# A change to a kernel

A Trainium2 kernel in raw Bass. Each change is traced through the code before it is run; then its result is given, and at the end why.

## The inputs

From the reference program:

~~~python
D_MODEL = 1024
BATCH = 1
SEQ = 256
DEPTH = 2
HEAD_DIM = 64
ROPE_DIM = HEAD_DIM // 4
ROPE_THETA = 500000.0
NORM_EPS = 1e-6
Q_BLOCK = 128
SCALE = HEAD_DIM ** -0.5
NEG = -1e30
FORCE = 1e9
NSA_HEADS = 5
CMP_BLOCK = 32
CMP_STRIDE = 16
CMP_HIDDEN = 128
SLC_BLOCK = 64
SLC_TOPN = 16
WIN = 512
DSA_HEADS = 5
IDX_HEADS = 8
IDX_DIM = 32
IDX_ROPE_DIM = IDX_DIM // 4
DSA_TOPK_MAX = 256
DIL_PAIRS = ((128, 1), (512, 4), (2048, 16))
DIL_HEADS_PER_GROUP = 2
DIL_HEADS = len(DIL_PAIRS) * DIL_HEADS_PER_GROUP
DIL_KEYS = DIL_PAIRS[0][0] // DIL_PAIRS[0][1] + 1
D_MIX = (NSA_HEADS + DSA_HEADS + DIL_HEADS) * HEAD_DIM
D_FF = 2816
CONV_WIDTH = 3
IN_SPLITS = (
    NSA_HEADS * HEAD_DIM,
    HEAD_DIM, HEAD_DIM,
    HEAD_DIM, HEAD_DIM,
    HEAD_DIM, HEAD_DIM,
    3 * NSA_HEADS,
    DSA_HEADS * HEAD_DIM, HEAD_DIM, HEAD_DIM,
    IDX_HEADS * IDX_DIM, IDX_DIM, IDX_HEADS,
    DIL_HEADS * HEAD_DIM, DIL_HEADS * HEAD_DIM, DIL_HEADS * HEAD_DIM,
)
DEPTH_2 = 1
def setup_inputs(seed=0):
    out = dict(first_inputs(seed))
    for name, value in second_inputs(seed + 1).items():
        if name != "x":
            out[name + "_2"] = value
    return out
def setup_inputs(seed=0):
    import zlib
    import numpy as np
    out = dict(_drawn_inputs(seed))
    spreads = {}
    factors = {'cmp_pos': 4.847,
     'conv_b': 3.905,
     'lru_b_a_2': 64.0,
     'lru_b_x_2': 52.181,
     'hgrn_norm_2': 3.982,
     'lru_conv_b_2': 4.097}
    for name, (base, spread) in spreads.items():
        noise = np.random.default_rng([zlib.crc32(name.encode()), seed]).standard_normal(out[name].shape)
        drawn = base * np.exp(spread * noise) if base else spread * noise
        out[name] = jnp.asarray(drawn.astype(out[name].dtype))
    for name, factor in factors.items():
        out[name] = (out[name] * factor).astype(out[name].dtype)
    return out
~~~

## The kernel

This version passes the check below. Parts that the changes do not touch are left out, as marked.

~~~python
from contextlib import ExitStack
from itertools import zip_longest
import numpy as np
import concourse.bass as bass
from concourse import mybir
F32 = mybir.dt.float32
F32R = mybir.dt.float32r
BF16 = mybir.dt.bfloat16
ALU = mybir.AluOpType
ACT = mybir.ActivationFunctionType
AX = mybir.AxisListType
D = 1024
L = 256
# ... lines 14 to 17 left out
RAW = 4
# ... lines 19 to 93 left out
        self.owner.prev = (self.sem, self.n)
# ... lines 95 to 104 left out
        self.e, self.counting, self.seen, self.prev = e, counting, {}, None
    def wait_ge(self, sem, value):
        if self.seen.get(sem.name, 0) < value:
            self.e.wait_ge(sem, value)
            self.seen[sem.name] = value
# ... lines 110 to 114 left out
def program(nc, wst, prm, msk, prm2, gains, lvl, xt, x, out):
    ctx = ExitStack()
    with ctx:
# ... lines 118 to 126 left out
        raw = sb("raw", [128, RAW, CH])
        whi = sb("whi", [128, SPL, CH], F32R)
        wlo = sb("wlo", [128, SPL, CH], F32R)
        X = sb("X", [128, 2, D])
        xn_at = nc.sbuf_base
        XN = sb("XN", [128, 2, D])
        hb2 = sb("hb2", [128, 8, 2, L], F32R)
        hh, hl = hb2[:, :, 0, :], hb2[:, :, 1, :]
        gh = sb("gh", [128, 2, 2, L], F32R)
        gl = sb("gl", [128, 2, 2, L], F32R)
# ... lines 137 to 152 left out
        th = sb("th", [128, 2, L])
        lv = sb("lv", [128, 8, 128], mybir.dt.uint16)
        PB = [ctx.enter_context(nc.psum_tensor(f"pb{i}", [128, 512], F32)) for i in range(8)]
# ... lines 156 to 219 left out
        XN2 = [XN[:, i // 2, 512 * (i % 2):512 * (i % 2) + 512].rearrange("p (f q) -> p f q", f=2) for i in range(4)]
# ... lines 221 to 225 left out
        scaled = XN[:, :, :].rearrange("p t (k q) -> p (t k) q", q=L)
        gain_sq = XN[:, 0, :]
# ... lines 228 to 231 left out
        odd_high = again("odd_high", fast_at, 2048, F32R)
        sums_at = [again(f"sums{i}", fast_at + 8192 + 6144 * i, 1536, F32) for i in range(2)]
        shared_high = again("shared_high", fast_at + 20480, 1536, F32R)
        shared_low = again("shared_low", fast_at + 26624, 1536, F32R)
        odd_low = again("odd_low", fast_at + 32768, 2048, F32R)
        token_sums = again("token_sums", fast_at + 40960, 512, F32)
# ... lines 238 to 245 stand in the diff
                    (0, 1): sums_at[1][:, 1024:1536]}
        def merged_at(b):
            if b >= 2:
                return hh[:, 2 * b:2 * b + 2, :], hl[:, 2 * b:2 * b + 2, :]
            return (mg[:, 0, :, :], mg[:, 1, :, :]) if b else (gh[:, 0, :, :], gl[:, 0, :, :])
        def mixed_at(b):
            if b < 2:
                return gh[:, b, :, :], gl[:, b, :, :]
# ... lines 254 to 263 left out
        def branch_bank(n, half, t):
            return t + (2 if n else 2 * half)
        MERGEB = ((4, 5), (0, 1))
        TQ, SQ, VQ, GQ, DQ = (Queue() for _ in range(5))
# ... lines 268 to 286 stand in the diff
        s_raw = [sem(f"s_raw{i}") for i in range(RAW)]
        s_xt = [sem("s_xt0"), sem("s_xt1")]
        s_x, s_ident = sem("s_x"), sem("s_ident")
        s_prm, s_msk, s_out, s_prm2, s_lvl, s_gb = (sem(n) for n in ("s_prm", "s_msk", "s_out", "s_prm2", "s_lvl", "s_gb"))
        s_t1, s_b22, s_q3 = ([sem(f"{n}{i}") for i in range(2)] for n in ("s_t1", "s_b22", "s_q3"))
        def landing(sems, j):
            return sems[j % 2], 16 * (j // 2 + 1)
# ... lines 294 to 297 left out
        nth = {m: n for n, m in enumerate(order)}
        def landed(m):
            return s_raw[m % RAW], 16 * (m // RAW + 1)
        def on_pool(m):
# ... lines 302 to 306 left out
            if name == "gate":
                n = BRANCHES.index(j)
# ... lines 309 to 319 left out
            return plan[m][1] < 2 and plan[m][2] == "in" and plan[m][3] == 5
        def stacked(m):
            return whi[:, split_slot(m), 0:1024].rearrange("p (k i c) -> p k i c", k=8, i=2)
        ups = [tile_at[2, "up", j, 0] for j in range(16)]
# ... lines 324 to 329 stand in the diff
            if m == downs[15]:
                return split_slot(ups[14])
            if m in downs:
                return ODD_SLOT if downs.index(m) % 2 else nth[last_out] % SPL
            return nth[m] % SPL
        def slot_before(m):
            if m in ups[2:]:
                return ups[ups.index(m) - 2]
            if m == downs[15]:
                return ups[14]
            if m in downs:
                return downs[downs.index(m) - 2] if downs.index(m) > 1 else last_out
# ... lines 342 to 346 left out
        def parts(m):
            if split_slot(m) == ODD_SLOT:
                return odd_high, odd_low
            return whi[:, split_slot(m), :], wlo[:, split_slot(m), :]
# ... lines 351 to 455 left out
        def tensor_program(e):
# ... lines 457 to 461 left out
            def weights_ready(m):
                q.wait_ge(*hi[m])
                for low in lows(m):
                    q.wait_ge(*low)
# ... lines 466 to 489 left out
            def tokens_half(m, t, bank, k0, first, last, ready, high_first=None, between=None,
                            source=lambda k: (hh[:, k, :], hl[:, k, :]), ks=(0, 1, 2, 3)):
                wh, wl = (w.rearrange("p (k c) -> p k c", k=4) for w in parts(m))
# ... lines 493 to 496 left out
                for k in ks:
                    high, low = source(k0 + k)
# ... lines 499 to 513 left out
            def very_first(m, banks, ready):
                wh, wl = (w.rearrange("p (k c) -> p k c", k=4) for w in parts(m))
# ... lines 516 to 530 left out
            def weights_high_first(m, banks, k0, pieces, ready):
                wh, wl = (w.rearrange("p (k c) -> p k c", k=4) for w in parts(m))
# ... lines 533 to 548 left out
            def features(m, bank, j, k0, k1, ready):
                wh, wl = (w.rearrange("p (k c) -> p k c", k=8) for w in parts(m))
# ... lines 551 to 562 left out
            def features_high_first(m, bank, ready, high):
                wh, wl = (w.rearrange("p (k c) -> p k c", k=8) for w in parts(m))
# ... lines 565 to 578 left out
            def wide_features(m, bank, j, k0, k1, ready):
                wh, wl = (w.rearrange("p (k c) -> p k c", k=8) for w in parts(m))
# ... lines 581 to 595 left out
            def wide_by_k(m, banks, ready, high):
                behind = 2
                wh, wl = (w.rearrange("p (k c) -> p k c", k=8) for w in parts(m))
# ... lines 599 to 613 left out
            def wide(m, banks, ready):
                wh, wl = (w.rearrange("p (k c) -> p k c", k=8) for w in parts(m))
# ... lines 616 to 624 left out
                for s, b in blocks:
                    for k in range(8):
                        e.matmul(b[:, 0:L], wl[:, k, s], hh[:, k, :], start=False, stop=False)
                for j, (s, b) in enumerate(blocks):
                    mm = e.matmul(b[:, :], wh[:, 7, s], hb2[:, 7, :, :].rearrange("p i q -> p (i q)"), start=False, stop=True)
                    mm.then_inc(*(used(m) if j else half_used(m)))
            def narrow_block(j, i):
                m = ups[j]
                wh, wl = (w.rearrange("p (k c) -> p k c", k=8) for w in parts(m))
                s, b = slice(128 * i, 128 * i + 128), up_half(j, i)
                q.wait_ge(*hi[m])
                bank_free(up_bank(j, i))
                for k in range(8):
                    e.matmul(b, wh[:, k, s], hh[:, k, :], start=k == 0, stop=False)
                    e.matmul(b, wh[:, k, s], hl[:, k, :], start=False, stop=False)
                q.wait_ge(*lo_of(m)[m])
# ... lines 641 to 646 stand in the diff
                sh, sl = (w.rearrange("p (k c) -> p k c", k=3) for w in sums_parts(j))
                ah, al = (g[:, j % 2, :, :].rearrange("p f (t q) -> p t f q", t=2) for g in (gh, gl))
                th_, tl_ = (g[j % 2].rearrange("p (i q) -> p i q", i=4) for g in (tokens_high, tokens_low))
                pair = {1: (ah[:, 0, 0, :], al[:, 0, 0, :], wh[:, 0, :], wl[:, 0, :]),
                        2: (ah[:, 0, 1, :], al[:, 0, 1, :], wh[:, 1, :], wl[:, 1, :]),
                        5: (th_[:, 1, :], tl_[:, 1, :], wh[:, 2, :], wl[:, 2, :]),
                        3: (th_[:, 3, :], tl_[:, 3, :], wh[:, 3, :], wl[:, 3, :]),
                        4: (ah[:, 1, 1, :], al[:, 1, 1, :], sh[:, 0, :], sl[:, 0, :]),
                        6: (th_[:, 2, :], tl_[:, 2, :], sh[:, 1, :], sl[:, 1, :]),
                        7: (th_[:, 0, :], tl_[:, 0, :], sh[:, 2, :], sl[:, 2, :])}
                for n in names:
                    if n in (1, 2, 3, 5):
                        weights_ready(m)
                    else:
                        q.wait_ge(*sums_lo[j])
                    if n in (1, 2, 4):
                        q.wait_ge(*gl_done[m])
                    else:
                        q.wait_ge(*tokens_lo[j])
                    b = PRODUCTB[n]
                    if j == 0:
                        bank_free(b)
# ... lines 669 to 676 stand in the diff
                    elif n == 7:
                        mm.then_inc(*sums_used(j))
            def down(m, j, last):
                wh, wl = (w.rearrange("p (k c) -> p k c", k=2) for w in parts(m))
                weights_ready(m)
                q.wait_ge(*gl_done[m])
# ... lines 683 to 685 left out
                for t in range(2):
                    s = slice(128 * t, 128 * t + 128)
                    for k in range(2):
                        ah, al = gh[:, j % 2, k, s], gl[:, j % 2, k, s]
                        for n in range(2):
                            o = PB[DOWNB[t, n]][:, :]
                            c = slice(512 * n, 512 * n + 512)
                            e.matmul(o, ah, wh[:, k, c], start=j == 0 and k == 0, stop=False)
                            e.matmul(o, ah, wl[:, k, c], start=False, stop=False)
                            mm = e.matmul(o, al, wh[:, k, c], start=False, stop=last and k == 1)
                    mm.then_inc(*(used(m) if t else half_used(m)))
            def down_quarter(l, t, n):
                j = LAST_DOWN[l]
                m = tile_at[l, "down", j, 0]
                wh, wl = (w.rearrange("p (k c) -> p k c", k=2) for w in parts(m))
                weights_ready(m)
                q.wait_ge(*gl_done[m])
# ... lines 703 to 710 left out
            def spread_scales(n, bank):
# ... lines 712 to 717 left out
                mm.then_inc(*spread(l))
                free[bank] = dve[l, "spread"]
            def layer(l):
# ... lines 721 to 767 left out
                first = tile_at[l, "in", 0, 0]
# ... lines 769 to 796 left out
                a0, u0 = tile_at[l, "up", 0, 0], tile_at[l, "up", 11, 0]
# ... lines 798 to 809 left out
                        wide(tile_at[l, "up", j, 0], (0, 1), n2)
                        wide(tile_at[l, "up", 11 + j, 0], (2, 3), n2)
# ... lines 812 to 1038 left out
            def second_block():
# ... lines 1040 to 1052 left out
                first = tile_at[2, "in", 4, 0]
# ... lines 1054 to 1060 left out
                def level_products(i):
# ... lines 1062 to 1071 left out
                    mm.then_inc(*mm_level(i, 1))
                    free[b] = picked[i, 1]
                def products(i):
# ... lines 1075 to 1077 left out
                    for f in range(2):
# ... lines 1079 to 1084 left out
                        mm.then_inc(*mm_level(i, f))
                        free[b] = picked[i, f]
                def chunks_between():
                    q.wait_ge(*level_w["between"])
                    for f in range(2):
                        bank_free(4 + f)
                        e.matmul(PB[4 + f][:, 0:256].rearrange("p (h q) -> p h q", h=2), W[1][:, f, 0:128],
                                 Z[0][:, :, f, 128:256], start=True, stop=True).then_inc(*mm_small("between", f))
                        free[4 + f] = act["between", f]
                def scan_values():
                    for t in range(2):
# ... lines 1096 to 1106 left out
                        mm.then_inc(*mm_small("scan", t))
                        free[4 + t] = dve["scan out", t]
                def scan_turned():
# ... lines 1110 to 1116 left out
                    mm.then_inc(*mm_small("scan turned"))
# ... lines 1118 to 1126 left out
                for i, name in enumerate(("wa", "wx")):
# ... lines 1128 to 1132 left out
                    mm.then_inc(*mm_small(name))
# ... lines 1134 to 1137 left out
                def pool_mixed():
# ... lines 1139 to 1143 left out
                    mm.then_inc(*mm_small("pool"))
# ... lines 1145 to 1152 left out
                def branch(n, half):
                    m = branch_tile(n, half)
                    c = 0 if n else 1024 * half
                    wh, wl = (w[:, c:c + 1024].rearrange("p (k c) -> p k c", k=2) for w in parts(m))
                    weights_ready(m)
                    q.wait_ge(*gl_done["y", n])
# ... lines 1159 to 1168 left out
                def merged_turned(half):
                    for t in range(2):
                        q.wait_ge(*b_used[3, half, t, "sum"])
                        for i in range(4):
# ... lines 1173 to 1176 left out
                            if t and i % 2:
                                mm.then_inc(*mm_small("merged", 2 * half + i // 2))
# ... lines 1179 to 1199 left out
                for (t, n), b in DOWNB.items():
                    free[b] = b_used["post1", t, n]
# ... lines 1202 to 1207 left out
                wide_by_k(ups[0], (0, 1), lp, [hh_done[("lp", 2), "column", k] for k in range(8)])
                for i in range(2):
                    free[up_bank(0, i)] = ff_low[2, 0, i]
                for j in range(1, 16):
                    narrow_block(j, 0)
                    free[up_bank(j, 0)] = ff_low[2, j, 0]
                    if j > 1:
                        quarter_products(j - 2, 4, 6, 7)
# ... lines 1216 to 1223 stand in the diff
        def scalar_program(e):
            q = SQ
            def split(m):
                if m is None:
                    return
                w = plan[m][5]
                q.wait_ge(*landed(m))
                if slot_before(m) is not None:
                    q.wait_ge(*used[slot_before(m)])
                if is_last(m):
                    e.activation(stacked(m)[:, :, 0, :], raw[:, m % RAW, 0:w].rearrange("p (k c) -> p k c", k=8),
                                 ACT.Copy).then_inc(*hi(m))
                elif in_halves(m):
                    for c, done in ((0, hi("half", m)), (CH // 2, hi(m))):
                        s = slice(c, c + CH // 2)
                        e.activation(whi[:, split_slot(m), s], raw[:, m % RAW, s], ACT.Copy).then_inc(*done)
                else:
                    e.activation(parts(m)[0][:, 0:w], raw[:, m % RAW, 0:w], ACT.Copy).then_inc(*hi(m))
# ... lines 1242 to 1268 left out
            def layer(l):
# ... lines 1270 to 1362 left out
                for j in range(11):
                    ahead(l, "up", j, 0)
                    for i in range(2):
                        q.wait_ge(*(used if i else half_used)[tile_at[l, "up", j, 0]])
                        if j:
                            q.wait_ge(*ff_conv[l, j - 1])
                        e.activation(ua[:, i, :], PB[i][:, L:2 * L], ACT.Copy).then_inc(*ff_low(l, j, i))
                    ahead(l, "up", 11 + j, 0)
                    if j:
                        q.wait_ge(*gl_done[tile_at[l, "down", j - 1, 0]])
# ... lines 1373 to 1380 left out
                        q.wait_ge(*(used if i else half_used)[tile_at[l, "up", 11 + j, 0]])
# ... lines 1382 to 1505 left out
            def second_block():
# ... lines 1507 to 1526 left out
                def scan_branch():
# ... lines 1528 to 1578 left out
                    for f in range(2):
                        q.wait_ge(*mm_small["between", f])
                        e.activation(sc[:, f, :], PB[4 + f][:, 0:256], ACT.Copy).then_inc(*act("between", f))
                    yield
                    for t in range(2):
                        q.wait_ge(*mm_small["scan", t])
                        q.wait_ge(*b_used[1, 1, 1, "sum"])
# ... lines 1586 to 1588 left out
                    q.wait_ge(*mm_small["scan turned"])
# ... lines 1590 to 1606 left out
                e.activation(th[:, :, :], halves(1), ACT.Square).then_inc(*act("gelu in"))
                ahead(2, "in", 2, 0)
                q.wait_ge(*dve["gelu in"])
                e.activation(th[:, :, :], th[:, :, :], ACT.Tanh, scale=float(np.sqrt(2.0 / np.pi))).then_inc(*act("gelu"))
# ... lines 1611 to 1613 left out
                for i, (dst, name) in enumerate(((T_r, "wa"), (T_i, "wx"))):
                    q.wait_ge(*mm_small[name])
# ... lines 1616 to 1638 left out
                def merged_high(half):
                    for b in (2 * half, 2 * half + 1):
                        q.wait_ge(*mm_small["merged", b])
# ... lines 1642 to 1644 left out
                for n, k in enumerate(BRANCHES):
                    for half in range(2):
                        for qq in gates_of(n == 0, half):
# ... lines 1648 to 1654 left out
                            if n == 0 and qq == 0:
                                q.wait_ge(*mm_small["pool"])
# ... lines 1657 to 1665 left out
                            for t in range(2) if qq % 2 else ():
                                q.wait_ge(*(used if t else half_used)[tile_at[2, "gate", k, qq]])
                                if n >= 2:
                                    q.wait_ge(*(b_used[0, qq // 2, t] if n == 2 else b_used[1, qq // 2, t, "sum"]))
# ... lines 1670 to 1692 left out
                def evict(j, i):
                    q.wait_ge(*(used if i or not j else half_used)[ups[j]])
# ... lines 1695 to 1698 left out
                    e.activation(E[:, 2 * (j % 2) + i, 0:L if j else 2 * L], up_half(j, i),
                                 ACT.Relu if j else ACT.Copy).then_inc(*ff_low(2, j, i))
                def square_up(j):
                    both = E[:, 2 * (j % 2):2 * (j % 2) + 2, 0:L]
                    q.wait_ge(*ff_low[2, j, 1])
                    if j > 1:
                        q.wait_ge(*gl_done[downs[j - 2]])
                        q.wait_ge(*tokens_sum[j - 2])
# ... lines 1707 to 1725 stand in the diff
                square_half(n, 1)
                quarters_high(0)
                for j in range(16):
                    evict(j, 0)
                    if j:
# ... lines 1731 to 1751 stand in the diff
            q.wait_ge(*dve["half"])
            e.activation(nscr[1], half, ACT.Copy).then_inc(*act("first"))
            layer(0)
            layer(1)
            second_block()
        def vector_program(e):
            q = VQ
            def split(m):
                if m is None or on_pool(m):
                    return
                w = plan[m][5]
                q.wait_ge(*hi[m])
                if slot_before(m) is not None:
                    q.wait_ge(*used[slot_before(m)])
                s = slice(CH // 2 if low_shared(m) else 0, w)
                high, low = parts(m)
                e.tensor_tensor(low[:, s], raw[:, m % RAW, s], high[:, s].bitcast(F32), ALU.subtract).then_inc(*lo_v(m))
# ... lines 1769 to 1779 left out
            def low_part(n, b, gain):
                q.wait_ge(*(hh_done[n, "column", 2 * b + 1] if n[0] == "lp" else hh_done[n, b]))
                for i in range(2):
                    k = 2 * b + i
                    e.scalar_tensor_tensor(hl[:, k, :], PB[TURNB[n[0]][b // 2][b % 2]][:, i * L:i * L + L], gain[:, k:k + 1],
                                           hh[:, k, :].bitcast(F32), ALU.mult, ALU.subtract).then_inc(*hl_done(n, k))
# ... lines 1786 to 1788 left out
            def summed(l, j, i, dst):
                if l < 2:
                    q.wait_ge(*ff_low[l, j, i])
                    e.tensor_tensor(dst, PB[i][:, 0:L], dst, ALU.add).then_inc(*ff_sum(l, j, i))
                    return
                q.wait_ge(*(used if i else half_used)[tile_at[l, "up", j, 0]])
                e.tensor_reduce(dst, PB[2 * (j % 2) + i][:, :].rearrange("p (h q) -> p q h", h=2), AX.X,
                                ALU.add).then_inc(*ff_sum(l, j, i))
            def add_out(l, t, n):
                m, xs = tile_at[l, "out", n, 1], X[:, t, 512 * n:512 * n + 512]
                q.wait_ge(*(used if t else half_used)[m])
                e.tensor_tensor(xs, xs, PB[OUTB[t, n]][:, :], ALU.add).then_inc(*x_new(("out", l), t, n))
            def add_down(l, t, n):
# ... lines 1802 to 1804 left out
                e.scalar_tensor_tensor(xs, PB[DOWNB[t, n]][:, :], norm_of["n2", l][:, 6 + t:7 + t], xs, ALU.mult,
                                       ALU.add).then_inc(*x_new(("down", l), t, n))
# ... lines 1807 to 1834 left out
            def layer(l):
# ... lines 1836 to 1887 left out
                def low_laid(b):
                    q.wait_ge(*hh_done[n1, b])
                    for k in (2 * b, 2 * b + 1):
                        e.scalar_tensor_tensor(hl[:, k, :], scaled[:, k, :], par("n10")[:, k:k + 1],
                                               hh[:, k, :].bitcast(F32), ALU.mult, ALU.subtract).then_inc(*hl_done(n1, k))
                def split_quarter(k):
                    s = slice(512 * k, 512 * k + 512)
                    q.wait_ge(*(hi[0] if k == 3 else hi["quarter", k]))
                    e.tensor_tensor(wlo[:, 0, s], raw[:, 0, s], whi[:, 0, s].bitcast(F32),
                                    ALU.subtract).then_inc(*(lo_v(0) if k == 3 else lo_v("quarter", k)))
# ... lines 1898 to 2098 left out
                        e.tensor_copy(spread_r, PB[4][:, 0:L]).then_inc(*dve(l, "spread"))
# ... lines 2100 to 2134 left out
            def attention(l):
# ... lines 2136 to 2195 left out
                def mixed(b):
                    high, low = mixed_at(b)
# ... lines 2198 to 2208 left out
            def post_gain(n, t, c, gain_at):
                q.wait_ge(*squares[n, t, c])
                q.wait_ge(s_gb, gain_at)
                cs = slice(512 * c, 512 * c + 512)
                e.tensor_tensor(XN[:, t, cs], PB[DOWNB[t, c]][:, :], gb[:, cs], ALU.mult).then_inc(*b_used(n, t, c))
            def post_add(n, t):
# ... lines 2215 to 2217 left out
                for c in range(2):
                    cs = slice(512 * c, 512 * c + 512)
# ... lines 2220 to 2224 left out
            def second_block():
# ... lines 2226 to 2261 left out
                e.tensor_copy(spread_r, PB[6][:, 0:L]).then_inc(*dve(2, "spread"))
# ... lines 2263 to 2446 left out
                e.tensor_tensor(s2, s2, xp, ALU.subtract).then_inc(*dve("pool diff"))
# ... lines 2448 to 2469 left out
                def merged_low(half):
                    for b in (2 * half, 2 * half + 1):
                        high, low = merged_at(b)
                        q.wait_ge(*hh_done["merged", b])
                        e.scalar_tensor_tensor(low, halves(MERGEB[half][b % 2]), 0.5, high.bitcast(F32), ALU.mult,
                                               ALU.subtract).then_inc(*b_used("merged", b))
                going = True
                for n, k in enumerate(BRANCHES):
                    for half in range(2):
# ... lines 2479 to 2492 left out
                        if n == 1 and half:
                            q.wait_ge(*dve["lru"])
                            e.scalar_tensor_tensor(th[:, :, :], th[:, :, :], 0.5, T_r, ALU.mult, ALU.mult).then_inc(*dve("lru out"))
                            keep_y(2, th[:, :, :])
                        for t in range(2):
# ... lines 2498 to 2502 left out
                            e.scalar_tensor_tensor(gt if n else ms, gt, 1.0, PB[branch_bank(n, half, t)][:, :], ALU.add,
                                                   ALU.mult).then_inc(*b_used(n, half, t))
                            if not (n or half or t):
                                next(deep)
                            if n:
                                q.wait_ge(*q.prev)
                                e.tensor_tensor(ms, ms, gt, ALU.add).then_inc(*b_used(n, half, t, "sum"))
# ... lines 2510 to 2527 left out
                def input_scale():
                    means(n)
                    for t in range(2):
                        q.wait_ge(*mean_sq[n, t])
                        v = e.scalar_tensor_tensor(zl[:, 6 + t:7 + t], zl[:, 4 + t:5 + t], 1e-6, zl[:, 4 + t:5 + t],
                                                   ALU.mult, ALU.mult)
                    v.then_inc(*dve("lp"))
                def weight_sums(j):
                    r, o = raw[:, downs[j] % RAW, :], sums_at[j % 2]
                    q.wait_ge(*landed(downs[j]))
                    q.wait_ge(*landing(s_t1, j))
                    if j > 1:
                        q.wait_ge(*sums_lo[j - 2])
                    e.tensor_tensor(o[:, 512:1024], r[:, 1536:2048], r[:, 1024:1536], ALU.add).then_inc(*dve())
                    q.wait_ge(*q.prev)
                    e.tensor_tensor(o[:, 0:512], o[:, 512:1024], r[:, 512:1024], ALU.add).then_inc(*summed_w(j))
                def sums_low(j):
                    q.wait_ge(*sums_hi[j])
                    high, low = sums_parts(j)
                    e.tensor_tensor(low, sums_at[j % 2], high.bitcast(F32), ALU.subtract).then_inc(*sums_lo(j))
                def token_blocks(j):
                    z = (cc, th)[j % 2][:, :, :]
                    if j:
                        q.wait_ge(*squared_u[j])
                        q.wait_ge(*tokens_lo[j - 1])
                    else:
                        for i in range(2):
                            q.wait_ge(*ff_low[2, j, i])
                        both = E[:, 0:2, :].rearrange("p f (h q) -> p f h q", h=2)
                        e.tensor_tensor(z, both[:, :, 0, :], both[:, :, 1, :], ALU.add).then_inc(*ff_sum(2, j))
                        q.wait_ge(*ff_sum[2, j])
                        e.scalar_tensor_tensor(z, z, 0.0, z, ALU.max, ALU.mult).then_inc(*ff_glu(2, j))
                        q.wait_ge(*ff_glu[2, j])
                    g = z.rearrange("p f (t q) -> p (f t) q", t=2)
                    ts = token_sums.rearrange("p (i q) -> p i q", i=4)
                    e.tensor_tensor(ts[:, 0:2, :], g[:, 0:2, :], g[:, 1:4:2, :], ALU.subtract).then_inc(*dve())
                    q.wait_ge(*q.prev)
                    e.tensor_tensor(ts[:, 2, :], ts[:, 0, :], g[:, 3, :], ALU.add).then_inc(*dve())
                    q.wait_ge(*q.prev)
                    e.tensor_tensor(ts[:, 3, :], ts[:, 2, :], g[:, 2, :], ALU.subtract).then_inc(*tokens_sum(j))
                def features_low(j):
                    m = downs[j]
                    q.wait_ge(*gh_done[m])
                    e.tensor_tensor(gl[:, j % 2, :, :], (cc, th)[j % 2][:, :, :], gh[:, j % 2, :, :].bitcast(F32),
                                    ALU.subtract).then_inc(*gl_done(m))
# ... lines 2573 to 2632 stand in the diff
            e.memset(kcm, 0.0).then_inc(*dve("kcm"))
            layer(0)
            layer(1)
            second_block()
        def pool_program(e):
            q = GQ
            def split(m):
                if not on_pool(m) and not low_shared(m):
                    return
                w = CH // 2 if low_shared(m) else plan[m][5]
                q.wait_ge(*(hi["half", m] if in_halves(m) else hi[m]))
                if slot_before(m) is not None:
                    q.wait_ge(*used[slot_before(m)])
                for c in range(0, w, PIECE):
                    s = slice(c, c + PIECE)
                    if c == CH // 2 and in_halves(m):
                        q.wait_ge(*hi[m])
                    if is_last(m):
                        k = slice(c // 64, (c + PIECE) // 64)
                        g = e.tensor_tensor(stacked(m)[:, k, 1, :], raw[:, m % RAW, s].rearrange("p (k c) -> p k c", c=64),
                                            stacked(m)[:, k, 0, :].bitcast(F32), ALU.subtract)
                        continue
                    g = e.tensor_tensor(wlo[:, split_slot(m), s], raw[:, m % RAW, s], whi[:, split_slot(m), s].bitcast(F32),
                                        ALU.subtract)
                g.then_inc(*lo_g(m))
            def weight_blocks(j):
                m = downs[j]
                q.wait_ge(*landed(m))
                if j > 1:
                    q.wait_ge(*hi[downs[j - 2]])
                    q.wait_ge(*sums_hi[j - 2])
                e.dma_start(raw[:, m % RAW, 1024:1536], wst[m, :, 0:512], accum_op=ALU.add).then_inc(landing(s_t1, j)[0], 16)
                q.wait_ge(*landing(s_b22, j))
                e.dma_start(sums_at[j % 2][:, 1024:1536], wst[m, :, 1024:1536],
                            accum_op=ALU.add).then_inc(landing(s_q3, j)[0], 16)
            def post_gain(t):
                q.wait_ge(s_gb, 48)
                q.wait_ge(*total[t, 0])
# ... lines 2671 to 2673 left out
                g.then_inc(*gain_g(t))
# ... lines 2675 to 2703 left out
            for zz in (Z[0], rl[:, 0, :]):
                g = e.memset(zz, 0.0)
# ... lines 2706 to 2715 left out
            m = ahead_to(m, 2, "gate", BRANCHES[2], 1)
            q.wait_ge(*mean_sq["scan"])
            e.tensor_tensor(r8, ss8, half, ALU.pow).then_inc(*powed("scan"))
            m = ahead_to(m, 2, "out", 1, 1)
# ... lines 2720 to 2728 stand in the diff
            q = DQ
            def load_xt(h):
                e.dma_start(XN[:, h, :].rearrange("p (i c) -> p i c", i=2),
                            xt[2 * h:2 * h + 2].rearrange("i p c -> p i c")).then_inc(s_xt[h], 16)
            def load_halves(m):
                quarters = wst[m].rearrange("(i a) (b c) -> i (a b) c", i=4, b=4)
                for h, landing in enumerate((s_half[m], s_raw[m])):
                    e.dma_start(raw[:, m, 1024 * h:1024 * h + 1024].rearrange("p (i c) -> p i c", i=2),
                                quarters[2 * h:2 * h + 2].rearrange("i p c -> p i c")).then_inc(landing, 16)
            def load(m):
                w = plan[m][5]
                if m >= RAW:
                    if is_raw(m - RAW):
                        q.wait_ge(*mm_cmp[m - RAW])
                    else:
                        q.wait_ge(*hi[m - RAW])
                        for low in lows(m - RAW):
                            q.wait_ge(*low)
                e.dma_start(raw[:, m % RAW, 0:w], wst[m, :, 0:w]).then_inc(s_raw[m % RAW], 16)
            e.dma_start(prmt[:, FIRST[0]:FIRST[1]], prm[:, FIRST[0]:FIRST[1]]).then_inc(s_first, 16)
            load_xt(0)
            load_halves(0)
            load_xt(1)
            load_halves(1)
            load(2)
            e.dma_start(X[:, :, :], x[0].rearrange("(t p) c -> p t c", t=2)).then_inc(s_x, 16)
# ... lines 2755 to 2757 left out
            second = tile_at[1, "up", 2, 0]
            outer = tiles_before(tile_at[2, "out", 0, 0])
            ffn = tiles_before(tile_at[2, "up", 0, 0])
            for m in range(RAW, NT):
                if m == RAW:
                    e.dma_start(mskt[:, :, :], msk).then_inc(s_msk, 16)
                if m == tile_at[0, "up", 0, 0]:
                    e.dma_start(gb[:, :], gains[0]).then_inc(s_gb, 16)
                if m == second:
                    q.wait_ge(*x_new[("out", 1), 1, 1])
                    e.dma_start(PQ[:, 0:NPRM2], prm2).then_inc(s_prm2, 16)
                    e.dma_start(lv[:, :, :], lvl).then_inc(s_lvl, 16)
                if m == outer:
                    q.wait_ge(*b_used["merged", 3])
                    e.dma_start(gb[:, :], gains[1]).then_inc(s_gb, 16)
                if m == ffn:
# ... lines 2774 to 2780 stand in the diff
                    else:
                        q.wait_ge(*b_used[3, 1, 1, "sum"])
                    e.dma_start(sums_at[j % 2][:, 1024:1536], wst[m, :, 1536:2048]).then_inc(landing(s_b22, j)[0], 16)
            for t in (1, 0):
                for n in range(2):
                    c = slice(512 * n, 512 * n + 512)
                    q.wait_ge(*x_new["post2", t, n])
                    e.dma_start(out[0, 128 * t:128 * t + 128, c], X[:, t, c]).then_inc(s_out, 16)
# ... lines 2789 to 2946 left out
~~~

## The check

Each version is built for the chip and then run in the instruction-level simulator with its race detector on. The run must end, and the outputs must be finite and agree with the reference within bounds. A version can fail by a data race, a semaphore race, a deadlock, NaN or inf, wrong values, a read of memory that it has not written, or a refusal by the build. The simulator fills memory that was never written with NaN and refuses most reads of bytes that still belong to an earlier tile.

## Change 1, to the kernel above

~~~diff
--- before.py
+++ after.py
@@ -238,8 +238,6 @@
         tokens_high = [again("tokens_high", xn_at, 512, F32R), mg[:, 0, :, :].rearrange("p f q -> p (f q)")]
         tokens_low = [again("tokens_low", xn_at + 2048, 512, F32R), mg[:, 1, :, :].rearrange("p f q -> p (f q)")]
         def sums_parts(j):
-            if j == 15:
-                return odd_high[:, 0:1536], odd_low[:, 0:1536]
             return shared_high, shared_low
         PRODUCTB = {1: 5, 2: 6, 4: 7, 3: 4, 5: 1, 6: 2, 7: 3}
         total_at = {(0, 0): sums_at[0][:, 0:512], (1, 0): sums_at[1][:, 0:512], (1, 1): sums_at[1][:, 512:1024],
@@ -268,19 +266,19 @@
         def signals(owner, names):
             return [Signal(owner, sem(n)) for n in names.split()]
         (warm_mm, half_used, used, turned, mm_qk, mm_idx, mm_cmp, mm_kv, mm_cs, mm_score, mm_pt, mm_val, mm_last, mm_ce,
-         mm_small, mm_level, spread, product, sums_used) = pe_all = signals(
+         mm_small, mm_level, spread, product, sums_used, last_part) = pe_all = signals(
             TQ, "warm_mm half_used used turned mm_qk mm_idx mm_cmp mm_kv mm_cs mm_score mm_pt mm_val mm_last mm_ce "
-                "mm_small mm_level spread product sums_used")
+                "mm_small mm_level spread product sums_used last_part")
         (hi, squares, diag, hh_done, proj0, qk_a, gate_exp, relu, tanh_h, exped, pt_a, last_v, ce_turned, mix_hh, act,
          ff_low, ff_cc, ff_tanh, gh_done, gated, normed_a, sums_hi, tokens_hi, squared_u) = act_all = signals(
             SQ, "hi squares diag hh_done proj0 qk_a gate_exp relu tanh_h exped pt_a last_v ce_turned mix_hh act "
                 "ff_low ff_cc ff_tanh gh_done gated normed_a sums_hi tokens_hi squared_u")
         (lo_v, x_new, mean_sq, hl_done, proj1, roped, qk_v, zeroed, pos_done, scored, cmp_v, maxed, normed, selected,
          mix_hl, pt_v, dve, ff_sum, ff_conv, ff_glu, gl_done, level_w, picked, b_used, divisor, sums_lo, tokens_sum, tokens_lo,
-         total, summed_w) = dve_all = signals(
+         total, summed_w, partial) = dve_all = signals(
             VQ, "lo_v x_new mean_sq hl_done proj1 roped qk_v zeroed pos_done scored cmp_v maxed normed selected "
                 "mix_hl pt_v dve ff_sum ff_conv ff_glu gl_done level_w picked b_used divisor sums_lo tokens_sum "
-                "tokens_lo total summed_w")
+                "tokens_lo total summed_w partial")
         lo_g, powed, zero_g, roped_g, ones_set, pool, gain_g = pool_all = signals(
             GQ, "lo_g powed zero_g roped_g ones_set pool gain_g")
         every = [*pe_all, *act_all, *dve_all, *pool_all]
@@ -324,6 +322,7 @@
         downs = [tile_at[2, "down", j, 0] for j in range(16)]
         last_out = tile_at[2, "out", 1, 1]
         ODD_SLOT = 3
+        EARLY = 3
         def split_slot(m):
             if m in ups:
                 return nth[ups[ups.index(m) % 2]] % SPL
@@ -641,6 +640,19 @@
                 for k in range(8):
                     mm = e.matmul(b, wl[:, k, s], hh[:, k, :], start=False, stop=k == 7)
                 mm.then_inc(*(used(m) if i else half_used(m)))
+            def last_quarter(t, n, bank, bank_read):
+                m = downs[15]
+                wh, wl = (w.rearrange("p (k c) -> p k c", k=4) for w in parts(m))
+                ah, al = (g[:, 1, :, :].rearrange("p f (t q) -> p t f q", t=2) for g in (gh, gl))
+                weights_ready(m)
+                q.wait_ge(*gl_done[m])
+                q.wait_ge(*bank_read)
+                o = PB[bank][:, :]
+                for k in range(2):
+                    e.matmul(o, ah[:, t, k, :], wh[:, 2 * n + k, :], start=k == 0, stop=False)
+                    e.matmul(o, ah[:, t, k, :], wl[:, 2 * n + k, :], start=False, stop=False)
+                    mm = e.matmul(o, al[:, t, k, :], wh[:, 2 * n + k, :], start=False, stop=k == 1)
+                mm.then_inc(*last_part(t, n))
             def quarter_products(j, *names):
                 m = downs[j]
                 wh, wl = (w.rearrange("p (k c) -> p k c", k=4) for w in parts(m))
@@ -669,8 +681,8 @@
                     o, (high, low, w_high, w_low) = PB[b][:, :], pair[n]
                     e.matmul(o, high, w_high, start=j == 0, stop=False)
                     e.matmul(o, high, w_low, start=False, stop=False)
-                    mm = e.matmul(o, low, w_high, start=False, stop=j == 15)
-                    if j == 15:
+                    mm = e.matmul(o, low, w_high, start=False, stop=j == 14)
+                    if j == 14:
                         mm.then_inc(*product(n))
                     elif n == 5:
                         mm.then_inc(*used(m))
@@ -1216,8 +1228,11 @@
                     narrow_block(j, 1)
                     free[up_bank(j, 1)] = ff_low[2, j, 1]
                     quarter_products(j - 1, 1, 2, 3, 5)
-                quarter_products(14, 4, 6, 7)
-                quarter_products(15, 1, 2, 3, 6, 7, 4, 5)
+                quarter_products(14, 6, 7, 4)
+                last_quarter(1, 0, 0, ff_low[2, 15, 1])
+                last_quarter(1, 1, PRODUCTB[1], partial[0, 0])
+                last_quarter(0, 0, PRODUCTB[2], partial[0, 0])
+                last_quarter(0, 1, PRODUCTB[6], partial["up"])
             layer(0)
             layer(1)
             second_block()
@@ -1707,19 +1722,22 @@
                     e.activation((cc, th)[j % 2][:, :, :], both, ACT.Square).then_inc(*squared_u(j))
                 def quarters_high(j):
                     q.wait_ge(*landed(downs[j]))
-                    q.wait_ge(*landing(s_t1, j))
+                    if j < 15:
+                        q.wait_ge(*landing(s_t1, j))
                     q.wait_ge(*used[slot_before(downs[j])])
                     e.activation(parts(downs[j])[0], raw[:, downs[j] % RAW, :], ACT.Copy).then_inc(*hi(downs[j]))
                 def sums_high(j):
                     q.wait_ge(*summed_w[j])
                     q.wait_ge(*landing(s_q3, j))
-                    q.wait_ge(*(used[downs[13]] if j == 15 else sums_used[j - 1] if j else used[last_out]))
+                    q.wait_ge(*(sums_used[j - 1] if j else used[last_out]))
                     e.activation(sums_parts(j)[0], sums_at[j % 2], ACT.Copy).then_inc(*sums_hi(j))
                 def features_high(j):
                     q.wait_ge(*(squared_u[j] if j else ff_glu[2, j]))
                     if j >= 2:
                         q.wait_ge(*sums_used[j - 2])
                     e.activation(gh[:, j % 2, :, :], (cc, th)[j % 2][:, :, :], ACT.Copy).then_inc(*gh_done(downs[j]))
+                    if j == 15:
+                        return
                     q.wait_ge(*tokens_sum[j])
                     e.activation(tokens_high[j % 2], token_sums, ACT.Copy).then_inc(*tokens_hi(j))
                 square_half(n, 0)
@@ -1731,21 +1749,24 @@
                         features_high(j - 1)
                     if j == 15:
                         quarters_high(15)
-                    if j:
+                    if j > 1:
                         sums_high(j - 1)
                     evict(j, 1)
                     if j:
                         square_up(j)
+                    if j == 1:
+                        sums_high(0)
+                    if 0 < j <= EARLY:
+                        quarters_high(j)
                     if j < 14:
                         split(ups[j + 2])
-                    if 0 < j < 15:
+                    if EARLY < j < 15:
                         quarters_high(j)
                 features_high(15)
-                sums_high(15)
                 q.wait_ge(*product[1])
                 q.wait_ge(*squared_u[14])
                 e.activation(E[:, 0, :], PB[PRODUCTB[1]][:, :], ACT.Copy).then_inc(*act("first product"))
-                for i, (t, c) in enumerate(((0, 0), (1, 0), (1, 1), (0, 1))):
+                for i, (t, c) in enumerate(((1, 0), (1, 1), (0, 0), (0, 1))):
                     q.wait_ge(*total[t, c])
                     e.activation((E[:, 2, :], E[:, 3, :], rl[:, 0, :], rl[:, 1, :])[i], total_at[t, c], ACT.Square, scale=1.0 / 32,
                                  accum_out=norm_of["post2"][:, 2 * t + c:2 * t + c + 1]).then_inc(*squares("post2", t, c))
@@ -2573,60 +2594,79 @@
                     q.wait_ge(*tokens_hi[j])
                     e.tensor_tensor(tokens_low[j % 2], token_sums, tokens_high[j % 2].bitcast(F32),
                                     ALU.subtract).then_inc(*tokens_lo(j))
-                weight_sums(0)
                 split(downs[0])
                 for j in range(16):
-                    if j == 1:
-                        input_scale()
-                    if 0 < j < 15:
+                    if j > EARLY and j < 15:
                         split(ups[j + 1])
                     if j > 1:
                         split(downs[j - 1])
                     if j:
                         features_low(j - 1)
+                    if j == 1:
+                        weight_sums(0)
+                    if 0 < j <= EARLY:
+                        split(ups[j + 1])
                     if j == 15:
-                        weight_sums(15)
                         split(downs[15])
                     if j:
                         sums_low(j - 1)
-                    token_blocks(j)
+                    if j < 15:
+                        token_blocks(j)
                     if 0 < j < 15:
                         weight_sums(j)
-                features_low(15)
-                sums_low(15)
+                    if j == 4:
+                        input_scale()
+                q.wait_ge(*gh_done[downs[15]])
+                e.tensor_tensor(gl[:, 1, :, :], th[:, :, :], gh[:, 1, :, :].bitcast(F32), ALU.subtract).then_inc(*gl_done(downs[15]))
                 one, up, upper, side = E[:, 0, :], sums_at[0][:, 512:1024], sums_at[0][:, 1024:1536], E[:, 1, :]
                 def bank(i):
                     q.wait_ge(*product[i])
                     return PB[PRODUCTB[i]][:, :]
-                q.wait_ge(*act["first product"])
-                e.tensor_tensor(total_at[0, 0], one, bank(2), ALU.add).then_inc(*total(0, 0))
-                e.tensor_tensor(up, bank(6), one, ALU.subtract).then_inc(*dve())
-                q.wait_ge(*q.prev)
-                e.tensor_tensor(side, up, bank(3), ALU.subtract).then_inc(*dve("side"))
-                e.tensor_tensor(upper, up, bank(7), ALU.subtract).then_inc(*dve())
-                q.wait_ge(*q.prev)
-                e.tensor_tensor(total_at[1, 0], bank(4), upper, ALU.subtract).then_inc(*total(1, 0))
-                e.tensor_tensor(total_at[1, 1], upper, bank(5), ALU.add).then_inc(*total(1, 1))
-                q.wait_ge(*dve["side"])
-                e.tensor_tensor(total_at[0, 1], side, bank(5), ALU.add).then_inc(*total(0, 1))
                 zz = norm_of["post2"]
-                q.wait_ge(s_gb, 48)
-                for t in (1, 0):
+                def add_part(t, n, bank):
+                    q.wait_ge(*last_part[t, n])
+                    q.wait_ge(*partial[t, n])
+                    e.tensor_tensor(total_at[t, n], PB[bank][:, :], total_at[t, n], ALU.add).then_inc(*total(t, n))
+                def right_gain(t):
+                    q.wait_ge(s_gb, 48)
                     q.wait_ge(*total[t, 1])
                     e.tensor_tensor(XN[:, t, 512:1024], total_at[t, 1], gb[:, 512:1024], ALU.mult).then_inc(*b_used("post2", t, 1))
+                def mean_of(t):
                     for c in range(2):
                         q.wait_ge(*squares["post2", t, c])
                     q.wait_ge(*dve["lp"])
                     e.scalar_tensor_tensor(zz[:, 4 + t:5 + t], zz[:, 2 * t:2 * t + 1], zl[:, 6 + t:7 + t],
                                            zz[:, 2 * t + 1:2 * t + 2], ALU.add, ALU.add).then_inc(*mean_sq("post2", t))
-                for t in (1, 0):
+                def close(t, c):
                     q.wait_ge(*powed["post2", t])
-                    q.wait_ge(*gain_g[t])
-                    q.wait_ge(*b_used["post2", t, 1])
-                    for c in range(2):
-                        cs = slice(512 * c, 512 * c + 512)
-                        e.scalar_tensor_tensor(X[:, t, cs], XN[:, t, cs], zz[:, 6 + t:7 + t], X[:, t, cs], ALU.mult,
-                                               ALU.add).then_inc(*x_new("post2", t, c))
+                    q.wait_ge(*(b_used["post2", t, 1] if c else gain_g[t]))
+                    cs = slice(512 * c, 512 * c + 512)
+                    e.scalar_tensor_tensor(X[:, t, cs], XN[:, t, cs], zz[:, 6 + t:7 + t], X[:, t, cs], ALU.mult,
+                                           ALU.add).then_inc(*x_new("post2", t, c))
+                q.wait_ge(*act["first product"])
+                q.wait_ge(*sums_lo[14])
+                e.tensor_tensor(total_at[0, 0], one, bank(2), ALU.add).then_inc(*partial(0, 0))
+                e.tensor_tensor(up, bank(6), one, ALU.subtract).then_inc(*partial("up"))
+                q.wait_ge(*partial["up"])
+                e.tensor_tensor(upper, up, bank(7), ALU.subtract).then_inc(*dve("upper"))
+                e.tensor_tensor(side, up, bank(3), ALU.subtract).then_inc(*dve("side"))
+                q.wait_ge(*dve["upper"])
+                e.tensor_tensor(total_at[1, 0], bank(4), upper, ALU.subtract).then_inc(*partial(1, 0))
+                e.tensor_tensor(total_at[1, 1], upper, bank(5), ALU.add).then_inc(*partial(1, 1))
+                q.wait_ge(*dve["side"])
+                e.tensor_tensor(total_at[0, 1], side, bank(5), ALU.add).then_inc(*partial(0, 1))
+                add_part(1, 0, 0)
+                add_part(1, 1, PRODUCTB[1])
+                right_gain(1)
+                add_part(0, 0, PRODUCTB[2])
+                mean_of(1)
+                add_part(0, 1, PRODUCTB[6])
+                right_gain(0)
+                close(1, 0)
+                mean_of(0)
+                close(1, 1)
+                close(0, 0)
+                close(0, 1)
             e.memset(PT[:, 0, 256:272], 0.0).then_inc(*zeroed("PT"))
             e.memset(PT[:, 1, :], 0.0).then_inc(*dve("warm"))
             e.memset(half, -0.5).then_inc(*dve("half"))
@@ -2720,9 +2760,9 @@
             q.wait_ge(*mm_small["scan", 1])
             e.memset(PT[:, 1, :], 0.0).then_inc(*zero_g("sums"))
             root("post1")
-            for j in range(16):
+            for j in range(15):
                 weight_blocks(j)
-            for t in range(2):
+            for t in (1, 0):
                 post_gain(t)
             root("post2", (1, 0))
         def sync_program(e):
@@ -2774,7 +2814,7 @@
                     q.wait_ge(*x_new["post1", 1, 1])
                     e.dma_start(gb[:, :], gains[2]).then_inc(s_gb, 16)
                 load(m)
-                if m in downs:
+                if m in downs[:15]:
                     j = downs.index(m)
                     if j > 1:
                         q.wait_ge(*sums_lo[j - 2])
~~~

### Trace

1. The diff, hunk by hunk.
- 238: `sums_parts(15)` loses its `odd_high`/`odd_low` case.
- 268: new signals `last_part` (TensorE) and `partial` (VectorE), two more semaphores.
- 324: `EARLY = 3`.
- 641: new `last_quarter(t, n, bank, bank_read)`; reads `parts(downs[15])` and `gh/gl[:, 1]`, six matmuls into `PB[bank]`.
- 669: the product groups stop, and `product(n)` fires, at j = 14.
- 1216: order 6, 7, 4 at j = 14; four `last_quarter` calls into banks 0, 5, 6, 2.
- 1707: `quarters_high(15)` drops the `s_t1` wait; `features_high(15)` skips tokens.
- 1731: `sums_high(0)` moves behind `square_up(1)`; `quarters_high(1..3)` move before `split`; `sums_high(15)` is removed; squares are reordered.
- 2573: the VectorE loop is reordered, `token_blocks(15)` and `weight_sums(15)` go, and there is a new tail with `partial` and `add_part`.
- 2720: `weight_blocks` runs for 0..14; `post_gain` runs for t = 1, 0.
- 2774: the `s_b22` DMA runs only for `downs[:15]`.

2. The increments in `quarter_products` after the change:
`if j == 14: mm.then_inc(*product(n))`, `elif n == 5: mm.then_inc(*used(m))`, `elif n == 7: mm.then_inc(*sums_used(j))`.
- j = 0..13: `used(downs[j])` and `sums_used(j)` are posted.
- j = 14: only `product(n)` is posted. `used(downs[14])` and `sums_used(14)` are no longer posted. In the passing version they were, and only j = 15 lacked them.
- `last_quarter` posts `last_part` only, so `used(downs[15])` stays unposted, as before.

3. Does anything still wait on `sums_used[14]`?
- `sums_high(j)` waits on `sums_used[j - 1]`. It runs for j = 0 (at loop j = 1) and for j - 1 = 1..14 (loop j = 2..15), so the highest key is 13.
- `features_high(j)` waits on `sums_used[j - 2]`; `features_high(15)` gives 13.
Both keys exist.

4. Does anything wait on `used[downs[14]]`? The printed waits that can take a key in `downs` have the form `used[slot_before(m)]`.
- For `downs[15]`, `slot_before` returns `ups[14]`.
- For other downs it returns `last_out` or `downs[index - 2]`, at most `downs[12]`.
- For `ups[2:]` it returns `ups[index - 2]`.
- `load(m)` waits on `hi` and `lows`, not on `used`.
No printed line asks for the key. The fall-through of `slot_before` (lines 342 to 346) is left out.

5. Values. In `quarter_products`, pair 1 is `ah[:,0,0]` times quarter 0 and pair 2 is `ah[:,0,1]` times quarter 1, and `total_at[0,0]` = P1 + P2. So quarters 0 and 1 are k = 0, 1 of column half 0. `weight_blocks` adds `wst[m,:,0:512]` into `raw[..., 1024:1536]`, which changes quarter 2, and pair 3 uses quarter 3 as loaded. With B12 = quarter 2 and B22 = quarter 3, the sums are:
- s1 = B12+B11 in raw.
- `o[512:1024]` = B22+B12+B11.
- `o[0:512]` adds B21.
- `o[1024:1536]` = B22+B12.
The tokens, with g = (A11, A21, A12, A22), are:
- ts0 = A11−A21.
- ts1 = A21−A22.
- ts2 = A11−A21+A22.
- ts3 = ts2−A12.

6. Test of C12 = P6 − P1 − P3 + P5.
- B11 terms: (A11−A21+A22) − A11 + (A21−A22) = 0.
- B12 terms: (A11−A21+A22) + (A21−A22) = A11.
- B22 terms: ts2 − ts3 = A12.
So C12 = A11·B12 + A12·B22, and quarter index = 2n + k. For `downs[15]` no accumulating DMA runs, so quarter 2 stays B12, and `wh[:, 2 * n + k, :]` with `ah[:, t, k, :]` is the plain product. Shapes are 128×128 by 128×512 in F32R, giving one bank.

7. Counts on `s_t1`, `s_b22` and `s_q3`. j = 0..14 post, and `landing` gives 16·(j//2+1): 128 on parity 0 for j = 14 and 112 on parity 1 for j = 13. `quarters_high(15)` skips its wait and `weight_sums(15)` is gone, so no wait for j = 15 remains.

8. Banks in the tail.
- Bank 0 is opened after `ff_low[2,15,1]`. ScalarE's queue is FIFO and the count covers its earlier evictions. `up_bank` is left out; product banks 1 to 7 leave bank 0 for it.
- Bank 5 was read by ScalarE's "first product" copy. `partial(0,0)` waits on `act["first product"]`, and `last_quarter(1,1)` waits on `partial[0,0]`.
- Bank 6 is read only by the `partial(0,0)` instruction, and `last_quarter(0,0)` waits on it.
- Bank 2 is read only by the `partial("up")` instruction, and `last_quarter(0,1)` waits on it.
- Banks 3, 4, 7 and 1 are not rewritten.
Each first matmul has `start=k == 0` in a bank whose earlier group is closed. Each `add_part` waits on `last_part[t,n]` and has one PSUM input. The Trainium skill's page "PSUM — Partial Sum Buffer" forbids two engines on one bank and quadrant at once; these waits keep them apart.

9. The removed `sums_low(15)` and `weight_sums(15)` carried ordering for `sums_at`.
- `sums_at[0]`: the last reads are `sums_high(14)` and `sums_low(14)`. The new `q.wait_ge(*sums_lo[14])` precedes the write of `total_at[0,0]`, and `sums_lo(14)` itself waited on `sums_hi[14]`.
- `sums_at[1]`: the last read is `sums_low(13)`. Its `sums_lo` count is below that of key 14, so the same wait covers `total_at[1,0]`, `[1,1]` and `[0,1]`. The DMA of j = 13 had landed before `sums_high(13)`.

10. `side = E[:,1,:]` was last read by `square_up(14)`. ScalarE waits on `squared_u[14]` before "first product", on which VectorE waits. The squares into `E[:,2]` and `E[:,3]` follow `square_up(15)` through `total`, `last_part`, `gl_done[downs[15]]`, `gh_done` and `squared_u[15]`. `right_gain(1)` writes `XN[:,1,512:1024]`, outside the token bytes. `post_gain(0)` and `right_gain(0)` write the first 4096 bytes of `XN`, which products 3, 5, 6 and 7 at j = 14 read. Both wait on a `total` that follows `last_part`, and matmuls complete in program order according to the Trainium skill's page "TensorE: Matmul & The Clock Gate".

11. Deadlock in the first trips.
- VectorE order: `split(downs[0])`, `token_blocks(0)`, `features_low(0)`, `weight_sums(0)`, `split(ups[2])`, `sums_low(0)`, `token_blocks(1)`.
- ScalarE order: `quarters_high(0)`, evictions of j = 0, `split(ups[2])`, `evict(1,0)`, `features_high(0)`, `evict(1,1)`, `square_up(1)`, `sums_high(0)`.
- `narrow_block(1,1)` precedes `quarter_products(0,...)` on TensorE and needs no sums. `sums_high(0)` needs `summed_w[0]`, which sits behind `features_low(0)`, already served by `gh_done`.
- `quarters_high(1)` waits on `used[last_out]`. `split(ups[3])` waits on `used[ups[1]]`, already posted.
- j = 2: `split(downs[1])`, `features_low(1)`, then `split(ups[3])`. TensorE first needs that low part in `narrow_block(3,0)`. `quarters_high(2)` needs `used[downs[0]]`, which needs `tokens_lo[0]` and no later work.
No cycle forms.

12. Raw slots and the delayed `weight_sums(0)`. A reload of slot `downs[0] % RAW` waits on `hi` and `lows` of `downs[0]`, and `lo_v(downs[0])` now comes before `weight_sums(0)` reads `raw[:, downs[0] % RAW]`. In the passing version `weight_sums(0)` stood before `split(downs[0])`, so that signal covered it. For j ≥ 1, `weight_sums(j)` still precedes `split(downs[j])`, which runs on trip j + 1. For j = 0 the order is now reversed.

13. Following it through. `load(downs[0] + 4)` waits on `hi[downs[0]]` and `lows(downs[0])`, both posted before trip 0 of the VectorE loop. Other waits on the sync queue, among them:
- After `load(downs[0])`: `b_used[3,1,1,"sum"]`, which is old.
- After `load(downs[1])`: the same.
- `sums_lo[0]` comes only after `load(downs[2])`.
- The loads in between wait on tiles with index below `downs[0]`.
With ups and downs interleaved, `downs[2]` is at least four tiles past `downs[0]`, so the reload is issued before the `sums_lo[0]` wait. The plan order and `lows` are left out. On the printed lines the DMA writes `raw[:, downs[0] % RAW, 0:w]` while `weight_sums(0)` reads columns 512:2048 of it, with no semaphore between them.

14. The tail. The squares run in order (1,0), (1,1), (0,0), (0,1), matching the `add_part` order. GpSimd's `post_gain(0)` needs `total[0,0]`, posted before `close(1,0)` waits on `powed`. `input_scale` at j = 4 precedes the `dve["lp"]` wait.

15. Weighing. Values, banks, counts and the tail close on quoted lines. The open fault is in steps 12 and 13: the read of the raw slot in `weight_sums(0)` is no longer ordered before the reload of that slot. The missing order holds on every schedule, so the race detector should report it early in the FFN loop, before any wrong value reaches an output. The forecast is a data race on `raw`.

Verdict before the run: it fails with a data race (chance of passing: 17 in 100).

### Result

The version failed with a data race.

~~~text
RaceCondition: Single-core race (core 0)
READ(raw) without proper synchronization with prior op WRITE(raw) that updates s_raw3 to 576, but this READ only waited on s_raw3 >= 560. The prior op is SDMA packets on HWDGE queue of SP (qSPDynamicHW) engines 0,1,2,3,4,5,6,7,8,9,10,11,12,13,14,15 (#159 on engine 0).
Prior Instruction I-11596 :  SP DMACopy wait:S[lo_v]>=102 out=[dt.float32@raw_set+6144:[[8192, 128], [1, 2048]]] in=[dt.float32@wst_set+37486592:[[2048, 128], [1, 2048]]] queue=qSPDynamicHW mode=Copy oob_is_err=True cce_op=AluOpType.bypass single_packet=False ant_dge_precooked=True  update:S[s_raw3]+=16
Current Instruction I-10227 : DVE TensorTensor wait:S[s_t10]>=16 out=[dt.float32@sums0_50_set+512:[[1536, 128], [1, 512]]] in=[dt.float32@raw_set+7680:[[8192, 128], [1, 512]], dt.float32@raw_set+7168:[[8192, 128], [1, 512]]] op=AluOpType.add  update:S[dve]++1
~~~

## Trying a fix

Steps 12 and 13 found it: `s_raw3` 576 is tile 143's load (37486592 = 143·262144), 560 tile 139, `downs[0]`. That load waits only for `lo_v` 102 beside `hi`. It must also wait for `summed_w[0]`, which leaves the new VectorE order intact.

~~~diff
--- before.py
+++ after.py
@@ -2785,4 +2785,6 @@
                         for low in lows(m - RAW):
                             q.wait_ge(*low)
+                    if m - RAW == downs[0]:
+                        q.wait_ge(*summed_w[0])
                 e.dma_start(raw[:, m % RAW, 0:w], wst[m, :, 0:w]).then_inc(s_raw[m % RAW], 16)
             e.dma_start(prmt[:, FIRST[0]:FIRST[1]], prm[:, FIRST[0]:FIRST[1]]).then_inc(s_first, 16)
~~~

`summed_w(0)` is posted by the second addition, which itself waits for the first, so both reads of the slot precede its reload. For later j the sums already stand before `split(downs[j])`. The new risk is a cycle through `features_low(0)`: it needs `ups[1]` and the ScalarE split of `ups[2]`, which likely load before tile 143. A second race in the rewritten tail could still have been hidden. Chance of passing: 82 in 100.

The patched version passed the check.

The run confirms that the two reads in `weight_sums(0)` now precede the reload; the patched version was not run on a chip. The patch cures the fault. The reload now waits for the delayed sums. For j ≥ 1 the sums still precede `split(downs[j])`, so no printed line needs the same wait. The forecast's place for `ups[2]` in the load order was a guess at left-out lines; the finished run shows no cycle.

## Why change 1 failed

The rule comes from the code: a raw slot's reload must be ordered behind every reader of that slot, directly or through a chain of signals, for example a later signal on the reader's queue. Before the change `weight_sums(0)` stood ahead of `split(downs[0])` on VectorE, so `lo_v(downs[0])` covered it. A chip would be exposed too: by the Trainium skill's page "Trainium Architecture — The Big Picture", engines synchronize only through semaphores, so the sums could take the next tile's weights.

The trace in hindsight. Step 12 decided it, and step 13 followed it to the reload. Step 13's "at least four tiles past `downs[0]`" rested on the left-out plan order; the message settles that the reload is not ordered behind the read. Step 4 rested on the left-out fall-through of `slot_before` and step 8 on the left-out `up_bank`; the patched version differs only in `load` and passed, so both doubts close in the simulator. The run showed no second fault.

To carry over. When a read of a DMA-refilled buffer slot is moved later on its engine's queue, check whether some signal that the reload waits on, directly or through a chain, still comes after that read, for the peeled first trip as well as the steady ones.
